# A change to a kernel

A Trainium2 kernel in Tile for eight cores. Each change is traced through the code before it is run; then its result is given, and at the end why.

## The inputs

From the reference program:

~~~python
D_MODEL = 1024
BATCH = 1
SEQ = 256
DEPTH = 2
GRID_W = 64
CTX_LEN = 256
N_MIXERS = 2
RET_HEADS = 4
RET_QK_DIM = D_MODEL // RET_HEADS
RET_V_DIM = 2 * D_MODEL // RET_HEADS
RET_CHUNK = 128
NAT_HEAD_DIM = 32
NAT_HEADS = D_MODEL // NAT_HEAD_DIM
NAT_WIN_ROWS = 8
NAT_WIN_COLS = 16
MLP_HIDDEN = 4 * D_MODEL
ROPE_BASE = 10000.0
LN_EPS = 1e-5
DN_ALPHA = (2.0 * DEPTH) ** 0.25
DN_BETA = (8.0 * DEPTH) ** -0.25
N_RET_LAYERS = (DEPTH + 1) // 2
N_NAT_LAYERS = DEPTH // 2
kernel_name = 'hybrid_retention_natten_dit'
_drawn_inputs = setup_float32
def setup_float32(seed: int = 0) -> dict:
    key = jax.random.key(0)
    ks = jax.random.split(key, 17)
    f32 = jnp.float32
    def nrm(k, shape, scale):
        return jax.random.normal(k, shape, f32) * scale
    qk_w = RET_HEADS * RET_QK_DIM
    v_w = RET_HEADS * RET_V_DIM
    base_decay = jnp.log(-jnp.log(1.0 - 2.0 ** (-5.0 - jnp.arange(RET_HEADS, dtype=f32))))
    return {
        'x': nrm(ks[0], (BATCH, SEQ, D_MODEL), 1.0),
        'c': nrm(ks[1], (BATCH, D_MODEL), 1.0),
        'ctx': nrm(ks[2], (BATCH, CTX_LEN, D_MODEL), 1.0),
        'c_ctx': nrm(ks[3], (D_MODEL,), 1.0),
        'ada_w': nrm(ks[4], (DEPTH, D_MODEL, 6 * D_MODEL), 0.5 * D_MODEL ** -0.5),
        'ada_b': nrm(ks[5], (DEPTH, 6 * D_MODEL), 0.02),
        'ret_w_in': nrm(ks[6], (N_RET_LAYERS, D_MODEL, 2 * qk_w + 2 * v_w), D_MODEL ** -0.5),
        'ret_w_o': nrm(ks[7], (N_RET_LAYERS, v_w, D_MODEL), DN_BETA * v_w ** -0.5),
        'ret_decay': base_decay + nrm(ks[8], (N_RET_LAYERS, 2, RET_HEADS), 0.1),
        'nat_w_in': nrm(ks[9], (N_NAT_LAYERS, D_MODEL, 3 * D_MODEL), D_MODEL ** -0.5),
        'nat_w_o': nrm(ks[10], (N_NAT_LAYERS, D_MODEL, D_MODEL), DN_BETA * D_MODEL ** -0.5),
        'nat_rpb': nrm(ks[11], (N_NAT_LAYERS, NAT_HEADS, 2 * NAT_WIN_ROWS - 1, 2 * NAT_WIN_COLS - 1), 0.1),
        'mlp_w1': nrm(ks[12], (DEPTH, D_MODEL, MLP_HIDDEN), D_MODEL ** -0.5),
        'mlp_w2': nrm(ks[13], (DEPTH, MLP_HIDDEN, D_MODEL), DN_BETA * MLP_HIDDEN ** -0.5),
        'ln_g': 1.0 + nrm(ks[14], (DEPTH, 2, D_MODEL), 0.02),
        'ln_b': nrm(ks[15], (DEPTH, 2, D_MODEL), 0.02),
    }
def setup_float32(seed=0):
    import zlib
    import numpy as np
    out = dict(_drawn_inputs(seed))
    spreads = {}
    factors = {'ada_b': 3.274, 'nat_rpb': 64.0}
    for name, (base, spread) in spreads.items():
        noise = np.random.default_rng([zlib.crc32(name.encode()), seed]).standard_normal(out[name].shape)
        drawn = base * np.exp(spread * noise) if base else spread * noise
        out[name] = jnp.asarray(drawn.astype(out[name].dtype))
    for name, factor in factors.items():
        out[name] = (out[name] * factor).astype(out[name].dtype)
    return out
def setup_inputs():
    return {k: jnp.asarray(v).astype(jnp.bfloat16) for k, v in setup_float32(0).items()}
~~~

## The kernel

This version passes the check below. Parts that the changes do not touch are left out, as marked.

~~~python
import numpy as np
import ml_dtypes
from concourse import mybir, bass
from concourse.libnrt import PhysicalAddress
BF = mybir.dt.bfloat16
F32 = mybir.dt.float32
ALU = mybir.AluOpType
ACT = mybir.ActivationFunctionType
AX = mybir.AxisListType
GROUPS = [list(range(8))]
ALPHA = (2.0 * 2) ** 0.25
EPS = 1e-5
def input_shard_spec():
    c8 = ("core_a", "core_b", "hbm")
    c4 = ("core_a", "core_b")
    return {
# ... lines 17 to 20 left out
        "mlp_w1": (None, None, c8),
# ... lines 22 to 45 left out
def _f32_consts():
# ... lines 47 to 50 left out
    src = (p[:, None] // 16 % 2 == p[None, :] // 64) & (p[:, None] % 16 == p[None, :] % 16)
    q = np.arange(192)
    sre = (q[None, :] // 64 == 1) & (p[:, None] % 16 == q[None, :] % 16)
    return np.concatenate([diff, hm, same / 1024.0, ALPHA * np.eye(128), src / 1024.0, sre / 1024.0], 1).astype(np.float32)
# ... lines 55 to 71 left out
def kernel(tc, ins, outs):
    import contextlib
    nc = tc.nc
    pid = nc.sync.partition_id()
    pid_a = nc.scalar.partition_id()
    jj = pid % 2
    hh = pid // 2
# ... lines 79 to 83 left out
    pad_dram = nc.dram_tensor("rpb_pad", (64, 128), BF)
    with contextlib.ExitStack() as es:
# ... lines 86 to 92 left out
        def bank(shape, dt=F32, nm="bank"):
            return psp.tile(shape, dt, name=nm, tag="bank")
        def after(dma, dep):
            tc.add_manual_dep(dma.ins, dep.ins.name, mybir.DependencyInfo(mybir.DependencyClass.Sync, mybir.DependencyReason.DATA), reason="pace")
            return dma
        V, S_, P_, T_ = nc.vector, nc.scalar, nc.gpsimd, nc.tensor
# ... lines 99 to 105 left out
        V.memset(epsc[:], EPS)
        pad = cst.tile([64, 128], BF, name="pad")
        V.memset(pad[:], 0.0)
        class Block:
            def __init__(self, st, *dsts):
                self.ctx = tc.collective(replica_groups=GROUPS, shared_outs=[d[:] for d in dsts], sems=len(dsts) + 1, stream=st)
                self.cc = self.ctx.__enter__()
                self.dsts, self.n = dsts, 0
            def p2p(self):
                self.passed = self.cc.sems[-1]
                self.told = self.cc.remote_sem_update_broadcast(self.passed).ins
            def swap(self, dst, src):
                arrived = self.cc.sems[self.n]
# ... lines 119 to 127 stand in the diff
                i = self.cc.remote_dma_broadcast_einops(dst[:] if out is None else out(dst), src, remote_sem=sem, **kw)
                self.cc.wait_inc(sem, i, acquire=[dst[:]])
                if self.n == len(self.dsts):
                    self.ctx.__exit__(None, None, None)
                return dst
            def a2a(self, src, sums=True):
                w = 1028 if sums else 1024
                return self.send(src[:, 0:w].bitcast(F32), out=lambda d: d[:, 0:w].bitcast(F32), rearrange="R (S t) f -> S (R t) f", sizes={"S": 8, "t": 16})
            def half(self, src, n):
                a, b = ((0, 512), (512, 1028))[n]
                return self.send(src[:, a:b].bitcast(F32), out=lambda d: d.bitcast(F32), rearrange="R (S t) f -> S (R t) f", sizes={"S": 8, "t": 16})
            def gather(self, src):
                return self.send(src, out=lambda d: d[:].rearrange("p r j c t -> p r (j c t)"), repeat="R p f -> S p R f")
        def rc_tile(nm, tag):
            return act.tile([128, 1028], BF, name=f"rc{nm}", tag=tag)
        def hT_tile(nm, tag):
# ... lines 144 to 152 stand in the diff
                dsts.append(mf1)
            elif nm[0] == "h":
                dsts += hT_tile(nm[1:], "hT" + nm[1:])
            else:
                rct[nm] = rc_tile(nm, "rc" + nm)
                dsts += [rct[nm][:, 0:512], rct[nm][:, 512:1028]] if nm in ("c0", "m11", "n0", "n1", "f0", "f1") else [rct[nm]]
        xb = Block(0, *dsts, og[0:64], og[64:128])
        xb.p2p()
        cvec = cst.tile([128, 2, 8], BF, name="cvec")
        S_.dma_start(out=cvec[:, 0], in_=ins["c"][0].rearrange("(p k) -> p k", p=128))
        S_.dma_start(out=cvec[:, 1], in_=ins["c_ctx"][:].rearrange("(p k) -> p k", p=128))
        S_.preload_act_table_set("natural_log_exp_and_others")
        adw = [ins["ada_w"][l].rearrange("(p k) n -> p k n", p=128) for l in range(2)]
        aw0a = wts.tile([128, 8, 256], BF, name="aw0a", tag="aw1")
        nc.sync.dma_start(out=aw0a[:], in_=adw[0][:, :, bass.ds(pid * 256, 256)])
        ab0a = cst.tile([128, 2], BF, name="ab0a")
        S_.dma_start(out=ab0a[:], in_=ins["ada_b"][0][bass.ds(pid_a * 256, 256)].rearrange("(b p) -> p b", p=128))
        cid = cst.tile([128, 128], BF, name="cid")
        S_.dma_start(out=cid[:], in_=bfc[:, 0:128])
# ... lines 172 to 177 left out
        nc.sync.dma_start(out=xown[:, 0], in_=ins["x"][0][bass.ds(jj * 128, 128), :])
        nc.sync.dma_start(out=xown[:, 1], in_=ins["ctx"][0][bass.ds(jj * 128, 128), :])
        win = ins["ret_w_in"][0].rearrange("(k p) n -> p k n", p=128)
# ... lines 181 to 186 left out
        V.tensor_scalar(out=th[:], in0=th[:], scalar1=1.0, scalar2=None, op0=ALU.add)
        V.reciprocal(th[:], th[:])
        scv = cst.tile([128, 8, 2], BF, name="scv")
        V.tensor_tensor(out=scv[:].rearrange("p k v -> p v k"), in0=th[:], in1=cvec[:], op=ALU.mult)
        fc = cst.tile([128, 708], F32, name="fc")
        diff, hm, blk, aid = fc[:, 0:128], fc[:, 128:132], fc[:, 132:260], fc[:, 260:388]
        dec = cst.tile([128, 2], BF, name="dec")
        S_.dma_start(out=dec[:], in_=ins["ret_decay"][0].rearrange("a b -> b a").broadcast_to([128, 2]))
        def ada_mm(w, nb):
            ps = bank([128, nb, 2], nm="ps_ada")
            for b in range(nb):
                for k in range(8):
                    T_.matmul(ps[:, b], lhsT=w[:, k, 128 * b:128 * b + 128], rhs=scv[:, k], start=(k == 0), stop=(k == 7))
            return ps
        def ada_send(ps, ab, nb, nm):
            mine = cst.tile([128, 2, nb], F32, name=f"mm{nm}")
            ev = V.tensor_tensor(out=mine[:], in0=ps[:].rearrange("p b v -> p v b"), in1=ab.unsqueeze(1).broadcast_to([128, 2, nb]), op=ALU.add)
            full = xb.send(mine[:], repeat="R p v b -> S p v R b")
            return full[:].rearrange("p v r b -> p v (r b)"), ev
# ... lines 206 to 212 stand in the diff
        after(load_wk(1), ev0)
        nc.sync.dma_start(out=wqk[:, :, 0], in_=win[:, :, bass.ds(hh * 256, 256)])
        wv = wts.tile([128, 8, 512], BF, name="wv", tag="wv")
        nc.sync.dma_start(out=wv[:], in_=win[:, :, bass.ds(hh * 512 + 2048, 512)])
        rope = cst.tile([128, 257], F32, name="rope")
        nc.sync.dma_start(out=rope[:], in_=ropec[bass.ds(jj * 128, 128), :])
        nc.sync.dma_start(out=fc[:, 0:132], in_=f32c[:, 0:132])
        wg = wts.tile([128, 8, 512], BF, name="wg", tag="wg")
        nc.sync.dma_start(out=wg[:], in_=win[:, :, bass.ds(hh * 512 + 4096, 512)])
        cosT = rope[:, 0:128].rearrange("p (r f) -> p r f", r=2).unsqueeze(2).broadcast_to([128, 2, 2, 64])
        sinT = rope[:, 128:256].rearrange("p (r f) -> p r f", r=2).unsqueeze(2).broadcast_to([128, 2, 2, 64])
        J = rope[:, 256:257]
        aw0b = wts.tile([128, 8, 512], BF, name="aw0b", tag="aw1")
# ... lines 226 to 228 left out
        for s in range(2):
            pt = bank([128, 8, 128], BF, nm="ps_xT")
# ... lines 231 to 234 left out
            else:
                S_.copy(xT[:, s], pt[:])
            warm(2)
        nc.sync.dma_start(out=aw0b[:], in_=adw[0][:, :, bass.ds(pid * 512 + 2048, 512)])
        S_.dma_start(out=ab0b[:], in_=ins["ada_b"][0][bass.ds(pid_a * 512 + 2048, 512)].rearrange("(b p) -> p b", p=128))
        warm(4)
        op1 = cst.tile([128, 2, 8], F32, name="op1")
        V.tensor_scalar(out=op1[:], in0=mod0[:, :, 8:16], scalar1=1.0, scalar2=None, op0=ALU.add)
        for s in range(2):
            for k in range(8):
                if k not in (1, 4, 7):
                    V.tensor_scalar(out=hT0[:, s, k], in0=xT[:, s, k], scalar1=op1[:, s, k:k + 1], scalar2=mod0[:, s, k:k + 1], op0=ALU.mult, op1=ALU.add)
# ... lines 247 to 250 left out
        P_.tensor_scalar(out=lam[:], in0=lam[:], scalar1=-1.0, scalar2=None, op0=ALU.mult)
        lf, lb = lam[:, 0:1], lam[:, 1:2]
        sm = cst.tile([128, 12], F32, name="sm")
        P_.tensor_tensor(out=sm[:, 0:1], in0=lf, in1=J, op=ALU.mult)
        P_.tensor_scalar(out=sm[:, 1:2], in0=J, scalar1=-1.0, scalar2=1.0, op0=ALU.mult, op1=ALU.add)
        P_.tensor_tensor(out=sm[:, 1:2], in0=sm[:, 1:2], in1=lb, op=ALU.mult)
        P_.tensor_tensor(out=sm[:, 2:3], in0=sm[:, 0:1], in1=sm[:, 1:2], op=ALU.subtract)
        P_.tensor_tensor(out=sm[:, 3:4], in0=sm[:, 0:1], in1=sm[:, 1:2], op=ALU.add)
        P_.tensor_scalar(out=sm[:, 3:4], in0=sm[:, 3:4], scalar1=128.0, scalar2=None, op0=ALU.mult)
        P_.tensor_scalar(out=sm[:, 4:6], in0=lam[:], scalar1=256.0, scalar2=None, op0=ALU.mult)
        P_.tensor_scalar(out=sm[:, 6:7], in0=J, scalar1=256.0, scalar2=128.0, op0=ALU.mult, op1=ALU.add)
        P_.tensor_scalar(out=sm[:, 7:8], in0=J, scalar1=-256.0, scalar2=384.0, op0=ALU.mult, op1=ALU.add)
        P_.tensor_tensor(out=sm[:, 6:8], in0=sm[:, 6:8], in1=lam[:], op=ALU.mult)
        P_.tensor_scalar(out=sm[:, 8:9], in0=lb, scalar1=-1.0, scalar2=None, op0=ALU.mult)
        nlb = sm[:, 8:9]
        msk = act.tile([128, 2, 2, 128], F32, name="msk", tag="msk")
# ... lines 267 to 269 left out
        P_.tensor_scalar(out=dpos, in0=diff, scalar1=0.0, scalar2=None, op0=ALU.max)
        P_.tensor_scalar(out=dneg, in0=diff, scalar1=0.0, scalar2=None, op0=ALU.min)
        def masks_act():
# ... lines 273 to 278 left out
            S_.activation(msk[:, 1, 0], diff, ACT.Exp, scale=sm[:, 2:3], bias=sm[:, 3:4])
        def masks_pool():
            P_.affine_select(out=e[0], in_=e[0], pattern=[[1, 128]], compare_op=ALU.is_ge, fill=0.0, base=0, channel_multiplier=-1)
            P_.affine_select(out=e[1], in_=e[1], pattern=[[-1, 128]], compare_op=ALU.is_ge, fill=0.0, base=0, channel_multiplier=1)
            P_.tensor_tensor(out=msk[:, 0, 0], in0=e[0], in1=e[1], op=ALU.add)
            P_.tensor_tensor(out=msk[:, 0, 1], in0=e[2], in1=e[3], op=ALU.add)
            P_.tensor_tensor(out=msk[:, 1, 1], in0=e[4], in1=e[5], op=ALU.add)
        qT = act.tile([128, 2, 2, 128], BF, name="qT", tag="qT")
        kT = kv[:, 0:512].rearrange("p (d s t) -> p d s t", d=2, s=2)
        vv = kv[:, 512:1536].rearrange("p (s e) -> p s e", s=2)
        kTp = kvp[:, 0:512].rearrange("p (d s t) -> p d s t", d=2, s=2)
        vvp = kvp[:, 512:1536].rearrange("p (s e) -> p s e", s=2)
        def proj(s, w, n=512, mid=None):
            ps = bank([128, n], nm="ps_proj")
            for k in range(8):
                if mid is not None and k in mid:
                    mid[k]()
                T_.matmul(ps[:], lhsT=hT0[:, s, k], rhs=w[:, k], start=(k == 0), stop=(k == 7))
            return ps
        qkb = act.tile([128, 2, 2, 256], BF, name="qkb", tag="qkb")
        rab = act.tile([128, 2, 256], F32, name="rab", tag="t4d")
        def rope_lat(ps, i):
# ... lines 301 to 304 left out
            first = V.tensor_tensor(out=ra, in0=pv, in1=cosT, op=ALU.mult)
            V.tensor_tensor(out=rb, in0=pv, in1=sinT, op=ALU.mult)
            V.tensor_tensor(out=ov[:, :, 0], in0=ra[:, :, 0], in1=rb[:, :, 1], op=ALU.subtract)
            V.tensor_tensor(out=ov[:, :, 1], in0=ra[:, :, 1], in1=rb[:, :, 0], op=ALU.add)
            return first
        def qk_tr(i, s):
            pt = bank([128, 2, 128], BF, nm="ps_qkT")
            for d in range(2):
                T_.transpose(pt[:, d], qkb[:, s, i, 128 * d:128 * d + 128], ident)
            V.tensor_copy((kT if i else qT)[:, :, s], pt[:])
        psk = proj(0, wqk[:, :, 1], 256)
        ps = proj(1, wqk[:, :, 1], 256)
        S_.activation(qkb[:, 1, 1], ps[:], ACT.Copy)
        psq = proj(0, wqk[:, :, 0], 256)
        ps = proj(1, wqk[:, :, 0], 256)
        S_.copy(qkb[:, 1, 0], ps[:])
# ... lines 321 to 334 stand in the diff
        def silu_gate(ps):
            tg = tmp.tile([128, 512], F32, name="tg")
            S_.activation(tg[:], ps[:], ACT.Exp, scale=-1.0)
            S_.activation(tg[:], tg[:], ACT.Ln, bias=1.0)
            S_.activation(tg[:], tg[:], ACT.Exp, scale=-1.0)
            return tg, ps
# ... lines 341 to 348 stand in the diff
        nc.sync.dma_start(out=cb[:, 128:992], in_=bfc[:, 128:992])
        nc.sync.dma_start(out=fc[:, 132:388], in_=f32c[:, 132:388])
        xr = act.tile([128, 2, 256], BF, name="xr")
        for s in range(2):
            for j in range(2):
                v = ins[("x", "ctx")[s]][0][bass.ds(pid * 16 + 128 * j, 16), :]
                nc.sync.dma_start(out=xr[64 * j:64 * j + 64, s], in_=v.rearrange("t (c f) -> c t f", c=4))
        nc.sync.dma_start(out=fc[:, 388:708], in_=f32c[:, 388:708])
        lng = cst.tile([128, 4, 256], BF, name="lng")
        lnb = cst.tile([128, 4, 256], BF, name="lnb")
        def load_ln(n):
            for j in range(2):
                for t_, nm in ((lng, "ln_g"), (lnb, "ln_b")):
                    v = ins[nm].rearrange("a b (c f) -> c (a b) f", c=4)
                    src = v[:, n].unsqueeze(1).broadcast_to([4, 16, 256]) if n < 3 else v[:, n].unsqueeze(0).broadcast_to([16, 4, 256])
                    P_.dma_start(out=t_[64 * j:64 * j + 64, n], in_=src)
        load_ln(0)
        load_ln(1)
# ... lines 367 to 376 stand in the diff
            if dep is not None:
                after(d, dep)
            w2.append(w)
        aw1 = wts.tile([128, 8, 768], BF, name="aw1", tag="aw1b")
        def load_aw1(a, b):
            return nc.sync.dma_start(out=aw1[:, a:b], in_=adw[1][:, a:b, bass.ds(pid * 768, 768)])
        load_w1(0)
        def mod_rows(l, parts, gates):
            mb = cst.tile([128, 64], BF, name=f"modbf{l}")
            for o, a in parts:
                V.tensor_copy(mb[:, o:o + 16].rearrange("p (n u c) -> p n c u", n=2, u=2), a.rearrange("p (n c u) -> p n c u", n=2, u=2))
            o, a = gates
            V.tensor_copy(mb[:, o:64].rearrange("p (v n i) -> p v n i", n=2, i=8), a)
            return mb
        def mod_rows2(l, mb):
            pt = bank([64, 128], BF, nm="ps_modT")
            T_.transpose(pt[:], mb[:], ident)
            rows = cst.tile([64, 128], BF, name=f"modrows{l}")
            V.tensor_copy(rows[:], pt[:])
            return rows
        def row_pair(rows, x):
            ps = bank([128, 2, 2, 128], nm="ps_rows")
# ... lines 399 to 402 left out
        def gate_mm(rows, r):
            pss = []
            for n in range(2):
                ps = bank([128, 4, 128], nm="ps_gate")
                for i in range(4):
                    T_.matmul(ps[:, i], lhsT=ident[0:64, r + 4 * n + i:r + 4 * n + i + 1].broadcast_to([64, 128]), rhs=rows[:], start=True, stop=True)
                pss.append(ps)
            return pss
        def gate_cp(pss, nm, tag=None):
            t_ = cst.tile([128, 1024], BF, name=nm, tag=tag or nm)
            for n in range(2):
                S_.copy(t_[:, 512 * n:512 * n + 512], pss[n][:].rearrange("p i f -> p (i f)"))
            return t_
        def gate_row(rows, r, nm, tag=None):
            return gate_cp(gate_mm(rows, r), nm, tag)
        def sel_e(c, j):
            o = 128 + 112 - (64 * j + 16 * c)
            return cb[:, o:o + 128]
        def sel_c(c):
            o = 368 + 48 - 16 * c
            return cb[:, o:o + 128]
        def row_sum(t, n):
            return t[:, 1024 + 2 * n:1026 + 2 * n].bitcast(F32)
        def row_sums(t):
            return t[:, 1024:1028].bitcast(F32)
        def sel_r(j):
            return fc[:, 388:516] if j is None else fc[:, 516 + 64 - 64 * j:516 + 192 - 64 * j]
# ... lines 430 to 448 stand in the diff
                self.ps = None
                self.tot = act.tile([128, 4], F32, name=f"tot{nm}")
                self.mv = [act.tile([128, 1], F32, name=f"mv{nm}{i}") for i in range(2)]
                self.pm = None
                self.bf = bf
            def pre(self):
                nm = self.nm
                self.axs = act.tile([128, 2], F32, name=f"axs{nm}")
                P_.memset(self.axs[:, 1:2], 0.0)
                j_ = tmp.tile([128, 256], BF, name="axj")
                V.tensor_scalar(out=j_[:], in0=self.ax, scalar1=ALPHA, scalar2=0.0, op0=ALU.mult, op1=ALU.add, accum_out=self.axs[:, 0:1])
            def begin(self):
                self.ps = bank([128, 256], nm="ps_red")
                if self.sums:
                    self.pm = bank([128, 3], nm="ps_st")
# ... lines 464 to 469 left out
            def add(self, rc, sel, selr, last):
# ... lines 471 to 474 left out
            def s1(self):
                tot = self.tot
                if not self.sums:
                    V.tensor_reduce(out=self.mv[0][:], in_=self.ps[:], axis=AX.X, op=ALU.add)
                sq = tmp.tile([128, 256], BF, name="sqs")
                S_.activation(sq[:], self.ps[:], ACT.Square, accum_out=self.mv[1][:])
                if self.sums:
                    V.tensor_scalar(out=tot[:, 0:1], in0=self.pm[:, 0:1], scalar1=self.pm[:, 1:2], scalar2=None, op0=ALU.add)
                    V.tensor_scalar(out=tot[:, 1:2], in0=tot[:, 0:1], scalar1=tot[:, 0:1], scalar2=-1.0, op0=ALU.mult, op1=ALU.mult)
            def s2(self):
                if not self.sums:
                    self.pm = bank([128, 3], nm="ps_st")
                    T_.matmul(self.pm[:, 0:1], lhsT=blk, rhs=self.mv[0][:], start=True, stop=True)
                T_.matmul(self.pm[:, 2:3], lhsT=blk, rhs=self.mv[1][:], start=True, stop=True)
            def s3(self):
                tot = self.tot
                if not self.sums:
                    V.tensor_copy(tot[:, 0:1], self.pm[:, 0:1])
                    V.tensor_scalar(out=tot[:, 1:2], in0=tot[:, 0:1], scalar1=tot[:, 0:1], scalar2=-1.0, op0=ALU.mult, op1=ALU.mult)
                V.tensor_scalar(out=tot[:, 2:3], in0=self.pm[:, 2:3], scalar1=tot[:, 1:2], scalar2=0.0, op0=ALU.add, op1=ALU.max)
                rstd_chain(tot[:, 3:4], tot[:, 2:3])
            def n1(self, A):
                self.t_ = tmp.tile([128, 256], F32, name="lnt")
                V.scalar_tensor_tensor(out=self.t_[:], in0=self.ps[:], scalar=self.tot[:, 0:1], in1=A, op0=ALU.subtract, op1=ALU.mult)
            def n2(self, B):
                self.hb = act.tile([128, 256], BF, name=f"hb{self.nm}", tag=f"hb{self.ti}")
                for u in range(2):
                    f = slice(128 * u, 128 * u + 128)
                    V.scalar_tensor_tensor(out=self.hb[:, f], in0=self.t_[:, f], scalar=self.tot[:, 3:4], in1=B[:, f], op0=ALU.mult, op1=ALU.add)
            def resid(self, li):
                nm = self.nm
                z = act.tile([128, 256], F32, name=f"z{nm}", tag=f"z{self.ti}")
                V.tensor_scalar(out=z[:], in0=self.ps[:], scalar1=self.tot[:, 0:1], scalar2=self.tot[:, 3:4], op0=ALU.subtract, op1=ALU.mult)
                P_.tensor_tensor(out=z[:], in0=z[:], in1=lng[:, li], op=ALU.mult)
                P_.tensor_tensor(out=z[:], in0=z[:], in1=lnb[:, li], op=ALU.add)
                return z[:]
            def tr(self):
                self.pt = [bank([128, 128], BF, nm="ps_hT") for u in range(2)]
                for u in range(2):
                    T_.transpose(self.pt[u][:], self.hb[:, 128 * u:128 * u + 128], ident)
            def send(self, block):
                hT = []
                for u in range(2):
                    hs = act.tile([128, 128], BF, name=f"hs{self.nm}{u}")
                    self.ev = V.tensor_copy(hs[:], self.pt[u][:])
                    hT.append(block.gather(hs[:]))
                return hT
        onT, rst, on, omv = [], [], [], []
        def o_stats(s):
            st = act.tile([128, 6], F32, name=f"ost{s}")
# ... lines 525 to 534 stand in the diff
            on.append(o_)
        def on_tr(s):
            pt = bank([128, 4, 128], BF, nm="ps_onT")
            for e4 in range(4):
                T_.transpose(pt[:, e4], on[s][:, 128 * e4:128 * e4 + 128], ident)
            o_ = act.tile([128, 4, 128], BF, name=f"onT{s}", tag=f"PT{s}")
            S_.copy(o_[:], pt[:])
            onT.append(o_)
        def ab(nm, pair, li, mid=None):
            a_ = cst.tile([128, 256], F32, name=f"A{nm}", tag=f"A{nm[-1]}")
            b_ = cst.tile([128, 256], F32, name=f"B{nm}", tag=f"B{nm[-1]}")
            V.scalar_tensor_tensor(out=a_[:], in0=pair[:, 1], scalar=1.0, in1=lng[:, li], op0=ALU.add, op1=ALU.mult)
            if mid is not None:
                mid()
            V.scalar_tensor_tensor(out=b_[:], in0=pair[:, 1], scalar=1.0, in1=lnb[:, li], op0=ALU.add, op1=ALU.mult)
            V.tensor_tensor(out=b_[:], in0=b_[:], in1=pair[:, 0], op=ALU.add)
            return a_, b_
        po = []
        def o_mm(s):
            ps = bank([128, 512], nm="ps_o")
            if s == 0:
                seq = [(0, 0, vv[:, 0]), (0, 1, vv[:, 1]), (1, 0, vvp[:, 0]), (1, 1, vvp[:, 1])]
            else:
                seq = [(0, 2, vv[:, 1]), (1, 2, vvp[:, 1])]
            for n, (o, b, v_) in enumerate(seq):
# ... lines 560 to 579 stand in the diff
            ps = bank([128, 512], nm="ps_y")
            for e4 in range(4):
                if mid is not None and e4 == 2:
                    mid()
                T_.matmul(ps[:], lhsT=onT[s][:, e4], rhs=wo[:, e4, 512 * n:512 * n + 512], start=(e4 == 0), stop=(e4 == 3))
            return ps
        def y_ev(s, n, ps):
            return V.scalar_tensor_tensor(out=ys[s][:, 512 * n:512 * n + 512], in0=ps[:], scalar=rst[s][:], in1=gt1[s][:, 512 * n:512 * n + 512], op0=ALU.mult, op1=ALU.mult, accum_out=row_sum(ys[s], n) if s == 0 else None)
        for n in range(2):
# ... lines 589 to 598 stand in the diff
        for r in range(4):
            nc.sync.dma_start(out=pad[16 * r:16 * r + 16, 48:79], in_=ins["nat_rpb"][0][:, 7 - r:11 - r, :])
        nc.sync.dma_start(out=pad_dram[:, :], in_=pad[:])
        hT1, ax1 = [None] * 2, [None] * 2
        rp0 = row_pair(rows0, 0)
        lc[0].begin()
        gt2 = [gate_row(rows0, 40, "g2_0")]
        lc[0].add(rcs[0], sel_c, sel_r(None), True)
        AB0 = [ab("00", rp0, 0, lc[0].s1)]
        on_tr(1)
        gmm = gate_mm(rows0, 56)
        lc[0].s2()
        gt2.append(gate_cp(gmm, "g2_1"))
        rp1 = row_pair(rows0, 2)
        lc[0].s3()
        gmm = gate_mm(rows0, 48)
        lc[0].n1(AB0[0][0][:])
        lc[0].n2(AB0[0][1][:])
        gt1.append(gate_cp(gmm, "g1_1"))
        psy0 = y_mm(1, 0, lc[0].tr)
        hT1[0] = lc[0].send(xb)
        load_ln(3)
        psy1 = y_mm(1, 1)
        y_ev(1, 0, psy0)
# ... lines 623 to 629 stand in the diff
        def load_nw(i, dep=None):
            d = nc.sync.dma_start(out=nw[:, i], in_=nwin[:, :, bass.ds(pid * 128 + 1024 * i, 128)])
            if dep is not None:
                after(d, dep)
        load_nw(1)
        ax1[0] = lc[0].resid(0)
        AB0.append(ab("01", rp1, 0))
        lc[1].begin()
        def rhs_k(hT, kk):
            return hT[kk // 4][:, :, :, kk % 4, :].rearrange("p r j t -> p j r t")
        def fblk(kk):
            return 2 * (kk % 4) + kk // 4
        def mlp1(l, hT, uT, m, mid=None):
            ps = bank([128, 2, 8, 16], nm="ps_u")
            for kk in range(8):
                if mid is not None and kk == 4:
                    mid()
                T_.matmul(ps[:], lhsT=w1[l][:, fblk(kk), 128 * m:128 * m + 128], rhs=rhs_k(hT, kk), start=(kk == 0), stop=(kk == 7))
            return square_relu(ps, uT, m)
        def square_relu(ps, uT, m):
# ... lines 650 to 652 left out
            return V.tensor_tensor(out=uT[:, m].rearrange("p j r t -> p (j r t)"), in0=ru[:], in1=ru[:], op=ALU.mult)
        def mlp1_halves(l, hT, uT, mids):
            ps = [bank([128, 2, 8, 16], nm="ps_u") for m in range(4)]
            for u in range(2):
                for m in range(4):
                    if (u, m) in mids:
                        mids[u, m]()
                    for kk in range(4 * u, 4 * u + 4):
                        T_.matmul(ps[m][:], lhsT=w1[l][:, fblk(kk), 128 * m:128 * m + 128], rhs=rhs_k(hT, kk), start=(kk == 0), stop=(kk == 7))
                    if u == 1:
                        square_relu(ps[m], uT, m)
        def mlp2_mm(l, uT, j, mid=None):
            ps = [bank([128, 512], nm="ps_y2") for n in range(2)]
            for n, ms in ((0, (0, 1, 2)), (1, (0, 1, 2)), (0, (3,)), (1, (3,))) if j == 0 else ((0, (0, 1, 2, 3)), (1, (0, 1, 2, 3))):
                if mid is not None and ms == (3,) and n == 0:
# ... lines 668 to 671 left out
        def mlp2_ev(ps, ys, j, gt, sums=True, halves=False):
            for n in range(2):
                if not sums:
                    ev = V.tensor_tensor(out=ys[:, j, 512 * n:512 * n + 512], in0=ps[n][:], in1=gt[:, 512 * n:512 * n + 512], op=ALU.mult)
                    continue
                ev = V.scalar_tensor_tensor(out=ys[:, j, 512 * n:512 * n + 512], in0=ps[n][:], scalar=1.0, in1=gt[:, 512 * n:512 * n + 512], op0=ALU.mult, op1=ALU.mult, accum_out=row_sum(ys[:, j], n))
                if halves:
                    xb.half(ys[:, j], n)
# ... lines 680 to 686 left out
        qz = act.tile([128, 4, 256], BF, name="qz", tag="msk")
        P_.memset(qz[:], 0.0)
        ones = cst.tile([128, 128], BF, name="ones")
        P_.memset(ones[:], 1.0)
        uT = [new_u("0"), new_u("1")]
        ysm = [new_ys("m00", "t4b"), new_ys("m01", "t4a")]
        def lc1a():
            lc[1].add(rcs[1], sel_c, sel_r(None), True)
            lc[1].s1()
        def lc1():
            lc[1].s2()
            lc[1].s3()
            lc[1].n1(AB0[1][0][:])
            lc[1].n2(AB0[1][1][:])
# ... lines 701 to 704 left out
        lc[1].tr()
        hT1[1] = lc[1].send(xb)
        mlp2_ev(ps0, ysm[0], 0, gt2[0], False)
        rcm[0][0] = xb.a2a(ysm[0][:, 0], False)
        ev01 = mlp2(0, uT[0], ysm[0], 1, gt2[0], False)
        rcm[0][1] = xb.a2a(ysm[0][:, 1], False)
        ax1[1] = lc[1].resid(0)
        pada = ada_mm(aw1, 6)
        mm1 = cst.tile([128, 2, 6], F32, name="mm1")
        V.tensor_tensor(out=mm1[:], in0=pada[:].rearrange("p b v -> p v b"), in1=ab1[:].unsqueeze(1).broadcast_to([128, 2, 6]), op=ALU.add)
        xb.send(mm1[:], repeat="R p v b -> S p v R b")
        mod1 = mf1[:].rearrange("p v r b -> p v (r b)")
        biasr = act.tile([128, 2, 4, 4, 64], BF, name="biasr", tag="t4e")
        for r in range(4):
            src = bass.AP(pad_dram, r * 16 * 128, [[1, 64], [128, 16], [1, 64]])
            d = nc.sync.dma_start(out=biasr[64 * (r % 2): 64 * (r % 2) + 64, r // 2].rearrange("p h i k -> p (h i) k"), in_=src)
            if r == 0:
                after(d, ev01)
        def bias_mask(j):
            b = biasr[:, j].rearrange("p h i k -> p (h i) k")
            P_.tensor_tensor(out=b, in0=b, in1=neg, op=ALU.add)
        le = [LN("e0", ax1[0], 0), LN("e1", ax1[1], 1, sums=True)]
        hT2 = [None] * 2
        mb1 = mod_rows(1, [(0, mod1[:, 0, 0:16]), (16, mod1[:, 1, 0:16]), (32, mod1[:, 0, 24:40])],
# ... lines 729 to 732 left out
        nc.sync.dma_start(out=nwo[:], in_=ins["nat_w_o"][0])
        mlp1(0, hT1[1], uT[1], 1)
        m2 = []
        mlp1(0, hT1[1], uT[1], 2, lambda: m2.append(mod_rows2(1, mb1)))
# ... lines 737 to 739 left out
        for j in range(2):
            le[0].add(rcm[0][j], lambda c, j=j: sel_e(c, j), sel_r(j), j == 1)
        le[0].s1()
        def le0():
# ... lines 744 to 746 left out
            le[1].pre()
# ... lines 748 to 753 left out
        hT2[0] = le[0].send(xb)
        mlp2_ev(pse, ysm[1], 0, gt2[1])
        rcm[1][0] = xb.a2a(ysm[1][:, 0])
# ... lines 757 to 759 left out
        AB1.append(ab("11", rp11, 1))
        bias_mask(1)
        ax2 = le[0].resid(1)
        kN = act.tile([128, 2, 256], BF, name="kN", tag="qT")
        vN = act.tile([128, 4, 4, 33], BF, name="vN", tag="S")
        P_.memset(vN[:, :, :, 32:33], 1.0)
        qs = act.tile([128, 256], BF, name="qs")
        def nat_proj(i, s, mid=None, at=0):
            ps = bank([128, 2, 8, 16], nm="ps_nat")
            for kk in range(8):
                if kk == at and mid is not None:
# ... lines 771 to 773 left out
        def nat_v(s, ps=None):
            ps = nat_proj(2, s) if ps is None else ps
            vT = tmp.tile([128, 256], BF, name="vT")
            S_.copy(vT[:], ps)
            return vT
        def nat_vt(s, vT, eng):
            pt = bank([128, 2, 128], BF, nm="ps_vT")
# ... lines 781 to 790 left out
        def score(j, hp, s, mid=None):
            ps = bank([128, 2, 256], nm="ps_sn")
            for i in range(2):
                h = 2 * hp + i
                if mid is not None and i == 1:
# ... lines 796 to 808 left out
        def ptr(j, hp, s, eng):
            pt = bank([128, 4, 128], BF, nm="ps_pT")
# ... lines 811 to 814 left out
            if eng is not S_:
                eng.tensor_copy(PT[:], pt[:])
            else:
                S_.copy(PT[:], pt[:])
# ... lines 819 to 821 left out
        def diag(j, hp):
            dg = act.tile([128, 2, 128], BF, name=f"dg{j}{hp}")
            V.tensor_tensor(out=dg[:], in0=ident.unsqueeze(1).broadcast_to([128, 2, 128]), in1=nmb[:, j, 2 * hp:2 * hp + 2].unsqueeze(2).broadcast_to([128, 2, 128]), op=ALU.mult)
            return dg
        def score_t(j, hp, dg):
            ps = bank([128, 2, 2, 128], nm="ps_st")
# ... lines 828 to 831 left out
        def pv(j, hp, s):
            if (j, s) not in pso:
                pso[j, s] = bank([128, 4, 33], nm="ps_on")
# ... lines 835 to 841 left out
        ol = act.tile([128, 2, 4, 33], F32, name="ol", tag="kv")
        def comb(j):
            V.tensor_tensor(out=cmb[:, j], in0=nmb[:, j], in1=nmx[:, j, 0], op=ALU.subtract)
            S_.activation(cmb[:, j], cmb[:, j], ACT.Exp)
        rs = act.tile([128, 2, 4], F32, name="rs")
        def weigh(j):
            V.tensor_tensor(out=ol[:, j], in0=pso[j, 0][:], in1=cmb[:, j].unsqueeze(2).broadcast_to([128, 4, 33]), op=ALU.mult)
        def nat_o1(j):
            V.tensor_tensor(out=ol[:, j], in0=ol[:, j], in1=pso[j, 1][:], op=ALU.add)
            V.reciprocal(rs[:, j], ol[:, j, :, 32])
            ob = act.tile([128, 128], BF, name=f"ob{j}")
            V.tensor_tensor(out=ob[:].rearrange("p (h d) -> p h d", h=4), in0=ol[:, j, :, 0:32], in1=rs[:, j].unsqueeze(2).broadcast_to([128, 4, 32]), op=ALU.mult)
            return ob
        def nat_o2(j, ob):
            pt = bank([128, 128], BF, nm="ps_obT")
            T_.transpose(pt[:], ob[:], ident)
            oT = act.tile([128, 128], BF, name=f"oT{j}")
            (S_.copy if j == 0 else V.tensor_copy)(oT[:], pt[:])
            return oT
        def nat_out_mm(oT):
            pss = [bank([128, 512], nm="ps_yn") for n in range(2)]
# ... lines 863 to 865 left out
        def nat_out_ev(j, pss):
            S_.activation(ysn[:, j, 0:512], pss[0][:], ACT.Copy, accum_out=row_sum(ysn[:, j], 0))
            xb.half(ysn[:, j], 0)
            V.tensor_scalar(out=ysn[:, j, 512:1024], in0=pss[1][:], scalar1=1.0, scalar2=0.0, op0=ALU.mult, op1=ALU.add, accum_out=row_sum(ysn[:, j], 1))
            xb.half(ysn[:, j], 1)
            rcn[j] = rct[f"n{j}"]
        pairs = [(0, 0), (0, 1), (1, 0), (1, 1)]
        def e1_add(j):
            le[1].add(rcm[1][j], lambda c, j=j: sel_e(c, j), sel_r(j), j == 1)
# ... lines 875 to 882 left out
        S_.activation(qs[:], psq, ACT.Copy, scale=32 ** -0.5)
        psk = nat_proj(1, 0, le[1].s2, 1)
        le[1].s3()
        S_.copy(kN[:, 0], psk)
# ... lines 887 to 893 left out
        g1n = gate_cp(g1p, "g1n", "g1_0")
        le[1].tr()
        hT2[1] = le[1].send(xb)
# ... lines 897 to 905 left out
        P_.tensor_tensor(out=nwo[:], in0=nwo[:], in1=g1n[:], op=ALU.mult)
        psk, psv = [bank([128, 2, 8, 16], nm="ps_nat") for i in range(2)]
# ... lines 908 to 913 left out
        ln.pre()
# ... lines 915 to 968 left out
        for j in range(2):
            ln.add(rcn[j], lambda c, j=j: sel_e(c, j), sel_r(j), j == 1)
# ... lines 971 to 978 left out
        hT3 = ln.send(xb)
        g2n = gate_row(rows1, 56, "g2n", "g1_1")
        ax3 = ln.resid(2)
        lf_ = LN("f", ax3, 0)
        lf_.pre()
# ... lines 984 to 994 left out
        def fin_begin(j):
            h = slice(64 * j, 64 * j + 64)
            fps.append(bank([128, 256], nm="ps_f"))
            fpm.append(bank([128, 4], nm="ps_fst"))
# ... lines 999 to 1008 left out
        def fin_stats(j):
# ... lines 1010 to 1012 left out
            S_.activation(sq[h], fps[j][h], ACT.Square, accum_out=fmv[h])
            V.tensor_scalar(out=t_[h, 0:1], in0=m[h, 0:1], scalar1=m[h, 1:2], scalar2=axm[h], op0=ALU.add, op1=ALU.add)
            V.tensor_scalar(out=t_[h, 1:2], in0=t_[h, 0:1], scalar1=t_[h, 0:1], scalar2=-1.0, op0=ALU.mult, op1=ALU.mult)
# ... lines 1016 to 1018 left out
        def fin_norm(j):
            h = slice(64 * j, 64 * j + 64)
            m, t_ = fpm[j], ftot
            V.tensor_scalar(out=t_[h, 2:3], in0=m[h, 2:3], scalar1=t_[h, 1:2], scalar2=0.0, op0=ALU.add, op1=ALU.max)
# ... lines 1023 to 1025 left out
            V.scalar_tensor_tensor(out=x[h], in0=fps[j][h], scalar=t_[h, 0:1], in1=lng[h, 3], op0=ALU.subtract, op1=ALU.mult)
            return x
        def fin_send(j, x):
            h, t_ = slice(64 * j, 64 * j + 64), ftot
            V.scalar_tensor_tensor(out=fhb[h], in0=x[h], scalar=t_[h, 3:4], in1=lnb[h, 3], op0=ALU.mult, op1=ALU.add)
            xb.send(fhb[h], repeat="R p f -> S p R f")
        rc3 = []
        for j in range(2):
            mlp2(1, u3, ys3, j, g2n, halves=True)
            rc3.append(rct[f"f{j}"])
# ... lines 1036 to 1049 left out
~~~

## The check

Each version is built for the chip and then run in the instruction-level simulator with its race detector on. The run must end, and the outputs must be finite and agree with the reference within bounds. A version can fail by a data race, a semaphore race, a deadlock, NaN or inf, wrong values, a read of memory that it has not written, or a refusal by the build. The simulator fills memory that was never written with NaN and refuses most reads of bytes that still belong to an earlier tile. Tile gives a tile its slot at its first write; tiles of one tag take their slots in the order in which the code first writes them, while other ready work may be reordered; a deadlock over slots is found when the kernel is built.

## Change 1, to the kernel above

~~~diff
--- before.py
+++ after.py
@@ -119,9 +119,11 @@
                 self.n += 1
                 for arm in tc.SwitchCoreId([mybir.EngineType.Pool], n=128):
                     pa = PhysicalAddress.from_phys(arm.pa.phys ^ 1)
-                    self.cc.remote_dma(dst, src, remote_sem=arrived, pid=pa.pnc, routing_id=arm.pa.rid, dma_engine_mask=0xFFFF)
+                    self.cc.remote_dma(dst.bitcast(F32), src.bitcast(F32), remote_sem=arrived, pid=pa.pnc, routing_id=arm.pa.rid, dma_engine_mask=0xFFFF)
                 self.cc.wait_inc(arrived, 16, acquire=[dst])
-                self.cc.wait_inc(self.passed, self.told.remote_sem_inc(), acquire=[dst])
+                if self.told is not None:
+                    self.cc.wait_inc(self.passed, self.told.remote_sem_inc(), acquire=[dst])
+                    self.told = None
             def send(self, src, out=None, **kw):
                 dst, sem = self.dsts[self.n], self.cc.sems[self.n]
                 self.n += 1
@@ -144,9 +146,9 @@
             return [act.tile([128, 8, 2, 4, 16], BF, name=f"hT{nm}{u}", tag=f"{tag}{u}") for u in "ab"]
         mf1 = cst.tile([128, 2, 8, 6], F32, name="mf1")
         og = act.tile([128, 8, 256], BF, name="og")
-        kvp = act.tile([128, 1536], BF, name="kvp")
+        kvp = act.tile([128, 1540], BF, name="kvp")
         mf0 = [cst.tile([128, 2, 8, nb], F32, name=f"mf0{nb}") for nb in (2, 4)]
-        dsts = [mf0[0], kvp, mf0[1]]
+        dsts = [mf0[0], kvp[:, 0:512], kvp[:, 512:1540], mf0[1]]
         rct = {}
         for nm in ("c0", "hc0", "c1", "hc1", "m00", "m01", "mf", "he0", "m10", "m11", "he1", "n0", "n1", "hn", "f0", "f1"):
             if nm == "mf":
@@ -206,7 +208,7 @@
         warm(11)
         ps = ada_mm(aw0a, 2)
         mod0, ev0 = ada_send(ps, ab0a[:], 2, "0a")
-        kv = act.tile([128, 1536], BF, name="kv", tag="kv")
+        kv = act.tile([128, 1540], BF, name="kv", tag="kv")
         ij = cst.tile([64, 12, 2, 4, 16], BF, name="ij")
         for j in range(2):
             P_.tensor_copy(ij[:, :, j], ident[0:64, 0:48].rearrange("p (g c) -> p g c", c=4).unsqueeze(3).broadcast_to([64, 12, 4, 16]))
@@ -321,14 +323,21 @@
         rope_lat(psk, 1)
         rope_lat(psq, 0)
         ps = proj(0, wv[:])
-        S_.copy(vv[:, 0], ps[:])
+        vs, vsp = [t[:, 1536:1540].bitcast(F32) for t in (kv, kvp)]
+        S_.activation(vv[:, 0], ps[:], ACT.Copy, accum_out=vs[:, 0:1])
         qk_tr(1, 0)
         qk_tr(1, 1)
+        xb.swap(kvp[:, 0:512], kv[:, 0:512])
         masks_act()
         ps = proj(1, wv[:])
-        evkv = V.tensor_copy(vv[:, 1], ps[:])
-        xb.swap(kvp[:], kv[:])
+        evkv = V.tensor_scalar(out=vv[:, 1], in0=ps[:], scalar1=1.0, scalar2=0.0, op0=ALU.mult, op1=ALU.add, accum_out=vs[:, 1:2])
+        xb.swap(kvp[:, 512:1540], kv[:, 512:1540])
         masks_pool()
+        vm = act.tile([128, 2, 2, 2], BF, name="vm")
+        def v_sums(o, v):
+            P_.tensor_copy(vm[:, o, :, 0], v)
+            P_.tensor_tensor(out=vm[:, o, :, 1], in0=v, in1=vm[:, o, :, 0], op=ALU.subtract)
+        v_sums(0, vs)
         qk_tr(0, 0)
         qk_tr(0, 1)
         sg = act.tile([128, 2, 512], F32, name="sg", tag="t4d")
@@ -341,8 +350,20 @@
         def silu_mul(s, t):
             V.tensor_tensor(out=sg[:, s], in0=t[0][:], in1=t[1][:], op=ALU.mult)
         g0 = silu_gate(proj(0, wg[:]))
+        S = act.tile([128, 2, 3, 128], BF, name="S", tag="S")
+        def scores(o, kt):
+            ps = bank([128, 3, 128], nm="ps_s")
+            for d in range(2):
+                T_.matmul(ps[:, 0], lhsT=kt[:, d, 0], rhs=qT[:, d, 0], start=(d == 0), stop=(d == 1))
+            for d in range(2):
+                T_.matmul(ps[:, 1:3].rearrange("p a b -> p (a b)"), lhsT=kt[:, d, 1], rhs=qT[:, d].rearrange("p a b -> p (a b)"), start=(d == 0), stop=(d == 1))
+            V.scalar_tensor_tensor(out=S[:, o, 0:2], in0=ps[:, 0:2], scalar=1.0 / 16.0, in1=msk[:, o], op0=ALU.mult, op1=ALU.mult)
+            V.scalar_tensor_tensor(out=S[:, o, 2], in0=ps[:, 2], scalar=1.0 / 16.0, in1=msk[:, o, 0], op0=ALU.mult, op1=ALU.mult)
+        scores(0, kT)
+        scores(1, kTp)
         pada = ada_mm(aw0b, 4)
         mod0b, ev0b = ada_send(pada, ab0b[:], 4, "0b")
+        v_sums(1, vsp)
         wo = wts.tile([128, 4, 1024], BF, name="wo", tag="wo")
         for i, dep in enumerate((evkv, ev0b)):
             after(nc.sync.dma_start(out=wo[:, 2 * i:2 * i + 2], in_=ins["ret_w_o"][0].rearrange("(e p) n -> p e n", p=128)[:, 2 * i:2 * i + 2]), dep)
@@ -367,10 +388,14 @@
         w1, w2 = [], []
         def load_w1(l, dep=None):
             w = wts.tile([128, 8, 512], BF, name=f"w1_{l}", tag=("w10", "wqk")[l])
+            w1.append(w)
+            if l == 0:
+                load_w1h(0)
+                return
             d = nc.sync.dma_start(out=w[:], in_=ins["mlp_w1"][l].rearrange("(k p) n -> p k n", p=128))
-            if dep is not None:
-                after(d, dep)
-            w1.append(w)
+            after(d, dep)
+        def load_w1h(u):
+            return nc.sync.dma_start(out=w1[0][:, 4 * u:4 * u + 4], in_=ins["mlp_w1"][0].rearrange("(k p) n -> p k n", p=128)[:, 4 * u:4 * u + 4])
         def load_w2(l, dep=None):
             w = wts.tile([128, 4, 1024], BF, name=f"w2_{l}", tag=("w20", "wv")[l])
             d = nc.sync.dma_start(out=w[:], in_=ins["mlp_w2"][l].rearrange("(e p) n -> p e n", p=128))
@@ -430,19 +455,7 @@
         def rstd_chain(out, var):
             S_.activation(out, var, ACT.Ln, bias=epsc[:])
             S_.activation(out, out, ACT.Exp, scale=-0.5)
-        S = act.tile([128, 2, 3, 128], BF, name="S", tag="S")
-        def scores(o, kt):
-            ps = bank([128, 3, 128], nm="ps_s")
-            for d in range(2):
-                T_.matmul(ps[:, 0], lhsT=kt[:, d, 0], rhs=qT[:, d, 0], start=(d == 0), stop=(d == 1))
-            for d in range(2):
-                T_.matmul(ps[:, 1:3].rearrange("p a b -> p (a b)"), lhsT=kt[:, d, 1], rhs=qT[:, d].rearrange("p a b -> p (a b)"), start=(d == 0), stop=(d == 1))
-            V.scalar_tensor_tensor(out=S[:, o, 0:2], in0=ps[:, 0:2], scalar=1.0 / 16.0, in1=msk[:, o], op0=ALU.mult, op1=ALU.mult)
-            V.scalar_tensor_tensor(out=S[:, o, 2], in0=ps[:, 2], scalar=1.0 / 16.0, in1=msk[:, o, 0], op0=ALU.mult, op1=ALU.mult)
-        scores(0, kT)
-        scores(1, kTp)
         m0v = mod0b.rearrange("p v (n i) -> p v n i", n=4)
-        mb0 = mod_rows(0, [(0, mod0b[:, 0, 8:24]), (16, mod0b[:, 1, 8:24])], (32, m0v[:, :, 0::3]))
         class LN:
             def __init__(self, nm, ax, ti, bf=False, sums=False):
                 self.nm, self.ax, self.ti, self.sums = nm, ax, ti, sums
@@ -525,10 +538,17 @@
             V.bn_stats(out=st[:], in_=po[s][:])
             mv = act.tile([128, 2], F32, name=f"omv{s}")
             V.bn_aggr(out=mv[:], in_=st[:])
-            omv.append(mv)
             r_ = act.tile([128, 1], F32, name=f"orstd{s}")
             rstd_chain(r_[:], mv[:, 1:2])
             rst.append(r_)
+        def o_mean(s):
+            m = bank([128, 2], nm="ps_om")
+            seq = [(o, b, b) for o in range(2) for b in range(2)] if s == 0 else [(o, 2, 1) for o in range(2)]
+            for n, (o, b, t) in enumerate(seq):
+                T_.matmul(m[:], lhsT=S[:, o, b], rhs=vm[:, o, t], start=(n == 0), stop=(n == len(seq) - 1))
+            mu = act.tile([128, 1], F32, name=f"omu{s}")
+            V.tensor_scalar(out=mu[:], in0=m[:, 0:1], scalar1=m[:, 1:2], scalar2=1.0 / 512.0, op0=ALU.add, op1=ALU.mult)
+            omv.append(mu)
         def on_mul(s):
             o_ = act.tile([128, 512], BF, name=f"on{s}", tag=f"PT{2 + s}")
             V.scalar_tensor_tensor(out=o_[:], in0=po[s][:], scalar=omv[s][:, 0:1], in1=sg[:, s], op0=ALU.subtract, op1=ALU.mult)
@@ -560,20 +580,16 @@
                 T_.matmul(ps[:], lhsT=S[:, o, b], rhs=v_, start=(n == 0), stop=(n == len(seq) - 1))
             po.append(ps)
         silu_mul(0, g0)
-        gt1, rws = [], []
-        def head0():
-            o_mm(0)
-            o_stats(0)
-        psg = proj(1, wg[:], 512, {4: head0, 6: lambda: rws.append(mod_rows2(0, mb0))})
-        rows0 = rws[0]
+        gt1 = []
+        o_mean(0)
+        o_mm(0)
         on_mul(0)
-        o_mm(1)
-        on_tr(0)
+        mb0 = mod_rows(0, [(0, mod0b[:, 0, 8:24]), (16, mod0b[:, 1, 8:24])], (32, m0v[:, :, 0::3]))
+        psg = proj(1, wg[:], 512, {5: lambda: on_tr(0)})
+        rows0 = mod_rows2(0, mb0)
+        o_stats(0)
+        gt1.append(gate_row(rows0, 32, "g1_0"))
         lc = [LN(f"c{s}", xr[:, s], s, bf=True, sums=(s == 0)) for s in range(2)]
-        lc[0].pre()
-        gt1.append(gate_row(rows0, 32, "g1_0"))
-        g1 = silu_gate(psg)
-        o_stats(1)
         rcs = []
         ys = [act.tile([128, 1028], BF, name=f"ys{s}", tag=f"uT{s}") for s in range(2)]
         def y_mm(s, n, mid=None):
@@ -589,10 +605,15 @@
             evy0 = y_ev(0, n, y_mm(0, n))
             xb.half(ys[0], n)
         rcs.append(rct["c0"])
+        lc[0].pre()
+        o_mean(1)
+        o_mm(1)
+        g1 = silu_gate(psg)
         silu_mul(1, g1)
         on_mul(1)
-        after(load_aw1(0, 4), evy0)
-        load_aw1(4, 6)
+        o_stats(1)
+        after(load_w1h(1), evy0)
+        load_aw1(0, 4)
         load_ln(2)
         ab1 = cst.tile([128, 6], BF, name="ab1")
         nc.sync.dma_start(out=ab1[:], in_=ins["ada_b"][1][bass.ds(pid * 768, 768)].rearrange("(b p) -> p b", p=128))
@@ -623,7 +644,7 @@
         evy1 = y_ev(1, 1, psy1)
         rcs.append(xb.a2a(ys[1], False))
         load_w2(0, evy1)
-        load_aw1(6, 8)
+        load_aw1(4, 8)
         nwin = ins["nat_w_in"][0].rearrange("(k p) n -> p k n", p=128)
         nw = wts.tile([128, 3, 8, 128], BF, name="nw", tag="wg")
         nwo = wts.tile([128, 1024], BF, name="nwo", tag="wo")
~~~

### Trace

1. The hunks, in order.
- `swap`: both operands bitcast to F32; the wait on `self.passed` happens once, then `told` becomes None.
- `kvp` grows to 1540 columns; `dsts` begins `mf0[0]`, `kvp[:, 0:512]`, `kvp[:, 512:1540]`, `mf0[1]`.
- `kv` grows to 1540 columns (tag "kv").
- V projections: `accum_out` into `vs`; two swaps; new tile `vm` and `v_sums` on GpSimd.
- `S`/`scores` move ahead of `ada_mm(aw0b, 4)`; `v_sums(1, vsp)` follows the send.
- `load_w1` for layer 0 is cut into halves by `load_w1h`.
- The old `scores` place and the early `mb0` go away.
- `o_stats` no longer supplies the mean; `o_mean` does, with one bank and `mu`.
- Head order changes: `o_mean`, `o_mm`, `on_mul`, `mb0`, `psg`, `rows0`, `o_stats`, `gt1`; `pre`, `o_mm(1)` and `silu_gate` move past the y loop.
- `load_aw1` becomes (0,4) and (4,8).

2. Do semaphore indices still pair with buffers? `self.n` runs: `ada_send(...,"0a")` takes 0 (`mf0[0]`, nb=2); the first swap takes 1, the second 2; `ada_send(...,"0b")` takes 3 (`mf0[1]`, nb=4). This matches the list. Later sends take entries in the unchanged order, shifted by one. Entries: 4 + 27 + 2 = 33, and `sems` is 34, so `sems[-1]` is index 33, which no transfer uses. Each `arrived` receives one DMA's 16 and one wait of 16.

3. Is the missing second wait on `passed` a semaphore fault? `told` is one broadcast from `p2p()`. `self.cc.wait_inc(self.passed, self.told.remote_sem_inc(), ...)` consumes it in the first swap. A second wait of that size would have asked for increments that nobody sends. The second swap's data is covered by its own `wait_inc(arrived, 16, acquire=[dst])`, whose dst is columns 512 to 1540, including `vsp` at 1536:1540. In both versions the DMA is written before the wait on `passed`, so no sender-side order was removed.

4. Bitcasts: a row is 3080 bytes. 0:512 is 256 fp32 words; 512:1540 is 514 words from byte 1024; 1536:1540 is two words at byte 3072. All are multiples of 4, and source and destination shapes agree. Both sides have 128 partitions and one dtype, so there is no cast.

5. Is every byte of each swap source written first? First swap: `qk_tr(1, 0)` and `qk_tr(1, 1)` write `kT[:, :, 0]` and `kT[:, :, 1]`, all 512 columns. Second swap: ScalarE writes `vv[:, 0]` and `vs[:, 0:1]`; VectorE writes `vv[:, 1]` and `vs[:, 1:2]`. That is 512:1536 plus 1536:1540, complete. Nothing later writes `kv` until `ol` takes the tag, after its readers.

6. Operand rules of the new accumulators: `ACT.Copy` with a fp32 `accum_out` appears in `nat_out_ev`, and the `mult 1.0, add 0.0` form with `accum_out` sits beside it, both from PSUM to a bf16 SBUF output. The sums land in fp32, so no low-precision accumulation arises.

7. `v_sums`: GpSimd reads `vs` (SBUF fp32) and writes `vm[:, o, :, 0]`, then `v` minus that into column 1. No PSUM operand occurs. The second instruction reads the first one's output; Tile orders that, and each core reads its own partitions. `v_sums(0)` fills o=0 for t=0,1; `v_sums(1, vsp)` fills o=1. `o_mean` reads `vm[:, o, t]`, [128, 2], all four pairs written.

8. Is the mean the same quantity? o_mm(0) uses blocks (0,0,vv0), (0,1,vv1), (1,0,vvp0), (1,1,vvp1); `seq` for s=0 gives (0,0,0), (0,1,1), (1,0,0), (1,1,1). For s=1, (0,2,1) and (1,2,1) match `vv[:, 1]` and `vvp[:, 1]`. The row mean of S·V is S·(row sums of V)/512, and `(m0 + m1) * 1/512` is that. The sums come from unrounded V while `o_mm` uses bf16 V; the difference is an average over 512 roundings, far below bf16 error. The high and low bf16 parts keep about 16 bits. The values hold. `in0` and a pointer scalar both in PSUM is the form `s1` uses, and the Trainium skill's PSUM page says pointer scalars do not count toward the one-tensor limit.

9. Moved `scores`: it reads `qT` (written by `qk_tr(0, *)` above), `msk` (mask calls above) and `kTp` (acquired). `S` still precedes `vN` in tag "S". `scores(1, kTp)` holds TensorE until the peer's first swap. Can the two cores wait on each other? Each core's first swap needs only its own `kT` and is written before any read of `kvp`; the second needs only its V projection, also earlier. `v_sums(1)` on GpSimd comes after both swaps and the `mod0b` send. No cycle.

10. Reordered head, names: `po[0]` and `omv[0]` exist before `on_mul(0)`; `sg[:, 0]` comes from `silu_mul(0, g0)`. `on_tr(0)` runs at k=5 and needs `on[0]`. `rst[0]` exists before the y loop, `rst[1]` before `y_ev(1, 0, ...)`. `rows0`, `gt1[0]` and `lc` precede their users; `mod_rows` and `m0v` are defined above. `on_mul(1)` precedes `on_tr(1)`; `pre` precedes `begin`.

11. PSUM slots: at `on_tr(0)` the live banks are po0, psg and the transpose. During the y loop: psg and two y banks, plus gate banks draining. Later: psg, the mean, po1. The instructions that release psg (`silu_gate`, `silu_mul`) and po0 (`o_stats(0)`) take no bank themselves. The pool's depth is not printed, but these counts stay small. The transpose inside psg's group writes another bank, so psg's written-bits are untouched.

12. Weight halves: `w1.append(w)` precedes `load_w1h(0)`, which uses `w1[0]`. Blocks 0:4 load at `load_w1(0)`, 4:8 at `after(load_w1h(1), evy0)`, before any `mlp1`. `fblk` reaches 0 to 7, all loaded. aw1 blocks 0:4 and 4:8 cover 8. `evy0` needs `wo`, queued earlier on sync, so the pacing is acyclic. `after(d, dep)` for layer 1 needs a dep; that call is in left-out lines.

13. Space: `kv` and `kvp` grow 8 bytes each, `vm` is 16 bytes, the `mu` tiles 4 each. Growth is small.

14. Weighing: no fault follows from the printed lines. The riskiest new access is `v_sums(1, vsp)` reading the peer's sums, closed by `wait_inc(arrived, 16, acquire=[dst])` over `kvp[:, 512:1540]`. A pass is forecast; the remaining doubt lies in the single wait on `passed` and the unseen layer-1 call.

Verdict before the run: it passes the check (chance of passing: 83 in 100).

### Result

The version passed the check.

## Why change 1 passed

A near version produced NaN or inf:

~~~text
concourse.bass_interp.WorkerFailure: Worker process crashed during simulation: 1 (exit code 1), 2 (exit code 1), 3 (exit code 1), 6 (exit code 1), 7 (exit code 1), 8 (exit code 1)
Worker 1 raised bass_rust.NonfiniteError: kv_212 has 1 nan elements, 0.0007599708171206226%
(The other workers' errors are in this exception's `raised`, and on stderr.)
~~~

From that version to this one:

~~~diff
--- before.py
+++ after.py
@@ -120,5 +120,5 @@
                 for arm in tc.SwitchCoreId([mybir.EngineType.Pool], n=128):
                     pa = PhysicalAddress.from_phys(arm.pa.phys ^ 1)
-                    self.cc.remote_dma(dst, src, remote_sem=arrived, pid=pa.pnc, routing_id=arm.pa.rid, dma_engine_mask=0xFFFF)
+                    self.cc.remote_dma(dst.bitcast(F32), src.bitcast(F32), remote_sem=arrived, pid=pa.pnc, routing_id=arm.pa.rid, dma_engine_mask=0xFFFF)
                 self.cc.wait_inc(arrived, 16, acquire=[dst])
                 if self.told is not None:
~~~

The easiest place to break is the second swap, because `kv[:, 512:1540]` mixes dtypes. `vs` is `kv[:, 1536:1540].bitcast(F32)`, so two fp32 sums sit in a bf16 tile. Read as bf16, the low half of an fp32 word is arbitrary mantissa bits, and with its eight exponent bits all set it reads as NaN or inf although the sum is finite.

The near version sent `dst, src` as bf16. Its message, "kv_212 has 1 nan elements, 0.0007599708171206226%", gives 1 in 131584 elements, which is 128 × 1028: exactly `kv[:, 512:1540]` counted as bf16. The run that passed computes the same `kv` and its outputs are finite and right, so neither a V value nor a whole sum is NaN; the element must be one of the 256 low halves of the sums.

The only differing line is `dst.bitcast(F32), src.bitcast(F32)`. As fp32, each sum is itself, and each pair of bf16 values takes its exponent from the upper one, so finite values stay finite. The deciding rule, a finiteness check on the operand in the dtype of the view through which it is read, comes from the message.

The values stay right because `vm` and `S` use the same block pairs in `o_mean` and `o_mm`. The near version was not run on a chip; there a same-dtype copy would likely move them unchanged.

The trace in hindsight. The forecast was right, but the trace missed the place that decided the near version. Step 4 reached the line and checked that "All are multiples of 4, and source and destination shapes agree" and that no cast occurs; it never asked how fp32 sums read in a bf16 operand. Step 5 proved the sources fully written, which rules out unwritten memory as a source of NaN.

Recounted: 33 entries and 34 semaphores, 3080 bytes a row, 514 words, 16 bytes for `vm`.

The pass settles the doubts of step 14: the single wait on `passed`, and the layer-1 `after(d, dep)`. Step 11 rested on a pool depth not printed, step 12 partly on a left-out call; both held in this run.

To carry over. When fp32 values are packed into the tail of a bf16 tile and the tile is then sent whole, check the dtype of the transfer's operands: here the simulator tests the source for NaN in that dtype, and sending the fp32 words through an fp32 view avoids a false NaN.
